# Attention value accumulation carried across steps, with delayed low-part splits and reordered FFN convolutions in the hand-scheduled section

A Trainium2 kernel in Tile, reviewed for correctness before it was run.

## The reference

~~~python
import jax, jax.numpy as jnp
from jax import lax
import numpy as np
D_MODEL = 1024
BATCH = 1
SEQ = 1024
DEPTH = 1
HEAD_DIM = 64
W_FOX = (D_MODEL * 3 // 8) // HEAD_DIM * HEAD_DIM
N_HEADS_FOX = W_FOX // HEAD_DIM
CONV_CH = D_MODEL // 4
W_DIL = D_MODEL - W_FOX - CONV_CH
N_HEADS_DIL = W_DIL // HEAD_DIM
DILATION_PAIRS = ((128, 1), (512, 4), (2048, 16))
CONV_K = 31
FFN_CONV_K = 3
D_FF = ((8 * D_MODEL // 3 + 127) // 128) * 128
Q_BLOCK = 128
EPS = 1e-6
OFF_QA = 0
OFF_KA = OFF_QA + W_FOX
OFF_VA = OFF_KA + W_FOX
OFF_FA = OFF_VA + W_FOX
OFF_QB = OFF_FA + N_HEADS_FOX
OFF_KB = OFF_QB + W_DIL
OFF_VB = OFF_KB + W_DIL
OFF_GV = OFF_VB + W_DIL
OFF_GG = OFF_GV + CONV_CH
N_IN = OFF_GG + CONV_CH
kernel_name = 'hybrid_fox_dilated_conformer_convffn'
def rmsnorm(x, g):
    xf = x.astype(jnp.float32)
    y = xf * lax.rsqrt(jnp.mean(xf * xf, axis=-1, keepdims=True) + EPS)
    return (y * g.astype(jnp.float32)).astype(x.dtype)
def layernorm(x, g, b):
    xf = x.astype(jnp.float32)
    mu = jnp.mean(xf, axis=-1, keepdims=True)
    xc = xf - mu
    y = xc * lax.rsqrt(jnp.mean(xc * xc, axis=-1, keepdims=True) + EPS)
    return (y * g.astype(jnp.float32) + b.astype(jnp.float32)).astype(x.dtype)
def causal_dwconv(x, w, b):
    k, c = w.shape
    y = lax.conv_general_dilated(x, w[:, None, :].astype(x.dtype), window_strides=(1,),
                                 padding=[(k - 1, 0)], dimension_numbers=('NWC', 'WIO', 'NWC'),
                                 feature_group_count=c)
    return y + b.astype(x.dtype)
def forgetting_attention(q, k, v, log_f):
    B, S, H, Dh = q.shape
    nb = S // Q_BLOCK
    c = jnp.cumsum(log_f, axis=1)
    c_k = jnp.transpose(c, (0, 2, 1))[:, :, None, :]
    qb = q.reshape(B, nb, Q_BLOCK, H, Dh).swapaxes(0, 1)
    cb = c.reshape(B, nb, Q_BLOCK, H).swapaxes(0, 1)
    kpos = jnp.arange(S)
    scale = Dh ** -0.5
    def block(args):
        qi, ci, i = args
        s = jnp.einsum('bqhd,bkhd->bhqk', qi, k, preferred_element_type=jnp.float32) * scale
        s = s + jnp.transpose(ci, (0, 2, 1))[..., None] - c_k
        qpos = i * Q_BLOCK + jnp.arange(Q_BLOCK)
        s = jnp.where(kpos[None, :] <= qpos[:, None], s, -jnp.inf)
        p = jax.nn.softmax(s, axis=-1)
        return jnp.einsum('bhqk,bkhd->bqhd', p.astype(v.dtype), v)
    o = lax.map(block, (qb, cb, jnp.arange(nb)))
    return o.swapaxes(0, 1).reshape(B, S, H, Dh)
def dilated_branch(q, k, v, window, dilation):
    B, S, H, Dh = q.shape
    blk = window // dilation
    span = blk * dilation
    sp = -(-S // span) * span
    nb = sp // span
    pad = ((0, 0), (0, sp - S), (0, 0), (0, 0))
    def strided(t):
        return jnp.pad(t, pad).reshape(B, nb, blk, dilation, H, Dh)
    qs, ks, vs = strided(q), strided(k), strided(v)
    def with_prev(t):
        prev = jnp.concatenate([jnp.zeros_like(t[:, :1]), t[:, :-1]], axis=1)
        return jnp.concatenate([prev, t], axis=2)
    kc, vc = with_prev(ks), with_prev(vs)
    s = jnp.einsum('bnqrhd,bnkrhd->bnrhqk', qs, kc, preferred_element_type=jnp.float32) * (Dh ** -0.5)
    qi = blk + jnp.arange(blk)
    ki = jnp.arange(2 * blk)
    delta = qi[:, None] - ki[None, :]
    band = (delta >= 0) & (delta <= blk)
    first = (jnp.arange(nb) == 0)[:, None, None] & (ki < blk)[None, None, :]
    valid = band[None] & ~first
    s = jnp.where(valid[None, :, None, None], s, -jnp.inf)
    m = jnp.max(s, axis=-1, keepdims=True)
    e = jnp.exp(s - m)
    l = jnp.sum(e, axis=-1)
    num = jnp.einsum('bnrhqk,bnkrhd->bnqrhd', e.astype(v.dtype), vc,
                     preferred_element_type=jnp.float32)
    num = num.reshape(B, sp, H, Dh)[:, :S]
    def to_seq(t):
        return jnp.transpose(t, (0, 1, 4, 2, 3)).reshape(B, sp, H)[:, :S]
    return num, to_seq(m[..., 0]), to_seq(l)
def dilated_mixture(q, k, v):
    parts = [dilated_branch(q, k, v, w, d) for (w, d) in DILATION_PAIRS]
    m_all = parts[0][1]
    for _, m, _ in parts[1:]:
        m_all = jnp.maximum(m_all, m)
    num = 0.0
    den = 0.0
    for n_p, m_p, l_p in parts:
        a = jnp.exp(m_p - m_all)
        num = num + a[..., None] * n_p
        den = den + a * l_p
    return (num / den[..., None]).astype(q.dtype)
def setup_inputs(seed: int = 0) -> dict:
    key = jax.random.key(seed)
    ks = jax.random.split(key, 20)
    f32 = jnp.float32
    def nrm(k, shape, scale):
        return jax.random.normal(k, shape, f32) * scale
    return {
        'x': nrm(ks[0], (BATCH, SEQ, D_MODEL), 1.0),
        'ln1_g': 1.0 + nrm(ks[1], (DEPTH, D_MODEL), 0.02),
        'w_in': nrm(ks[2], (DEPTH, D_MODEL, N_IN), D_MODEL ** -0.5),
        'b_forget': jax.random.uniform(ks[3], (DEPTH, N_HEADS_FOX), f32, 1.0, 4.0),
        'g_out_fox': 1.0 + nrm(ks[4], (DEPTH, W_FOX), 0.02),
        'g_out_dil': 1.0 + nrm(ks[5], (DEPTH, W_DIL), 0.02),
        'conv_w': nrm(ks[6], (DEPTH, CONV_K, CONV_CH), CONV_K ** -0.5),
        'conv_b': nrm(ks[7], (DEPTH, CONV_CH), 0.02),
        'cnorm_g': 1.0 + nrm(ks[8], (DEPTH, CONV_CH), 0.02),
        'cnorm_b': nrm(ks[9], (DEPTH, CONV_CH), 0.02),
        'w_o': nrm(ks[10], (DEPTH, D_MODEL, D_MODEL), D_MODEL ** -0.5),
        'ln2_g': 1.0 + nrm(ks[11], (DEPTH, D_MODEL), 0.02),
        'w_up': nrm(ks[12], (DEPTH, D_MODEL, 2 * D_FF), D_MODEL ** -0.5),
        'ffn_conv_w': nrm(ks[13], (DEPTH, FFN_CONV_K, 2 * D_FF), FFN_CONV_K ** -0.5),
        'ffn_conv_b': nrm(ks[14], (DEPTH, 2 * D_FF), 0.02),
        'w_down': nrm(ks[15], (DEPTH, D_FF, D_MODEL), D_FF ** -0.5),
        'g_final': 1.0 + nrm(ks[16], (D_MODEL,), 0.02),
    }
def reference(x, ln1_g, w_in, b_forget, g_out_fox, g_out_dil, conv_w, conv_b, cnorm_g, cnorm_b,
              w_o, ln2_g, w_up, ffn_conv_w, ffn_conv_b, w_down, g_final):
    B, S, _ = x.shape
    for l in range(DEPTH):
        h = rmsnorm(x, ln1_g[l])
        p = jnp.einsum('bsd,dn->bsn', h, w_in[l])
        qa = p[..., OFF_QA:OFF_KA].reshape(B, S, N_HEADS_FOX, HEAD_DIM)
        ka = p[..., OFF_KA:OFF_VA].reshape(B, S, N_HEADS_FOX, HEAD_DIM)
        va = p[..., OFF_VA:OFF_FA].reshape(B, S, N_HEADS_FOX, HEAD_DIM)
        log_f = jax.nn.log_sigmoid(p[..., OFF_FA:OFF_QB].astype(jnp.float32)
                                   + b_forget[l].astype(jnp.float32))
        ya = forgetting_attention(qa, ka, va, log_f).reshape(B, S, W_FOX)
        ya = rmsnorm(ya, g_out_fox[l])
        qb = p[..., OFF_QB:OFF_KB].reshape(B, S, N_HEADS_DIL, HEAD_DIM)
        kb = p[..., OFF_KB:OFF_VB].reshape(B, S, N_HEADS_DIL, HEAD_DIM)
        vb = p[..., OFF_VB:OFF_GV].reshape(B, S, N_HEADS_DIL, HEAD_DIM)
        yb = dilated_mixture(qb, kb, vb).reshape(B, S, W_DIL)
        yb = rmsnorm(yb, g_out_dil[l])
        yc = p[..., OFF_GV:OFF_GG] * jax.nn.sigmoid(p[..., OFF_GG:N_IN])
        yc = causal_dwconv(yc, conv_w[l], conv_b[l])
        yc = jax.nn.silu(layernorm(yc, cnorm_g[l], cnorm_b[l]))
        y = jnp.concatenate([ya, yb, yc], axis=-1)
        x = x + jnp.einsum('bsd,de->bse', y, w_o[l])
        h2 = rmsnorm(x, ln2_g[l])
        u = jnp.einsum('bsd,df->bsf', h2, w_up[l])
        u = causal_dwconv(u, ffn_conv_w[l], ffn_conv_b[l])
        hidden = jax.nn.silu(u[..., :D_FF]) * u[..., D_FF:]
        x = x + jnp.einsum('bsf,fd->bsd', hidden, w_down[l])
    return rmsnorm(x, g_final)
_first_inputs = setup_inputs
def setup_inputs(seed=0):
    import zlib
    import numpy as np
    out = dict(_first_inputs(seed))
    spreads = {}
    factors = {'g_out_fox': 5.617,
     'g_out_dil': 5.144,
     'conv_b': 5.781,
     'cnorm_g': 8.0,
     'cnorm_b': 8.0,
     'ln2_g': 4.691,
     'ffn_conv_b': 4.942,
     'g_final': 2.862}
    for name, (base, spread) in spreads.items():
        noise = np.random.default_rng([zlib.crc32(name.encode()), seed]).standard_normal(out[name].shape)
        drawn = base * np.exp(spread * noise) if base else spread * noise
        out[name] = __import__('jax').numpy.asarray(drawn.astype(out[name].dtype))
    for name, factor in factors.items():
        out[name] = (out[name] * factor).astype(out[name].dtype)
    return out
_narrow_inputs = setup_inputs
def setup_inputs(seed=0):
    out = dict(_narrow_inputs(seed))
    wider = {'g_out_fox': 3.61, 'g_out_dil': 3.62, 'cnorm_g': 4.6, 'cnorm_b': 4.33, 'g_final': 3.23}
    for name, times in wider.items():
        mean = out[name].mean()
        out[name] = (mean + times * (out[name] - mean)).astype(out[name].dtype)
    return out
_drawn_inputs = setup_inputs
def setup_inputs(seed=0):
    import zlib
    import numpy as np
    out = dict(_drawn_inputs(seed))
    spreads = {}
    factors = {}
    for name, (base, spread) in spreads.items():
        noise = np.random.default_rng([zlib.crc32(name.encode()), seed]).standard_normal(out[name].shape)
        drawn = base * np.exp(spread * noise) if base else spread * noise
        out[name] = __import__('jax').numpy.asarray(drawn.astype(out[name].dtype))
    for name, factor in factors.items():
        out[name] = (out[name] * factor).astype(out[name].dtype)
    return out
~~~

## The kernel before

This version passed the check below.

Parts that the change does not touch are left out, as marked.

~~~python
from itertools import chain
from contextlib import ExitStack, nullcontext
import concourse.bass as bass
import concourse.tile as tile
from concourse import mybir
from concourse._compat import with_exitstack
F32 = mybir.dt.float32
F32R = mybir.dt.float32r
BF16 = mybir.dt.bfloat16
AF = mybir.ActivationFunctionType
ALU = mybir.AluOpType
PSUM = bass.MemoryType.PSUM
P = 128
S = 1024
D = 1024
DT = D // P
NT = S // P
HALF = 512
NFOX = 6
NPAIR = 3
DFF = 2816
NFF = DFF // P
EPS = 1e-6
BIG = 1e30
WS = (2, 2, 0.6, 2, 0.6, 2, 0.6, 2)
WT = (1.4, 1.0, 1.8, 1.4, 1.4, 1.4, 2.2, 0.2)
TOTAL = sum(WS) + sum((n // 2 + 1) * w for n, w in enumerate(WT))
AHEAD = (3, 1, 1), 2
F1 = (9, 12, 14, 18, 21, 23, 27, 30)
F3 = (2, 4, 6, 14, 1, 6, 10)
FE = (0, 6, 6, 5)
ORD = (1, 6, 7, 5, 4, 2, 3)
UORD = (1, 6, 5, 3, 2, 7, 4)
PARTS = ((0, 1, 2), (3, 4, 5), (6, 7, 8))
NPR = sum(len(g) for g in PARTS)
LAST = 2 * NPR
NL = NFF - LAST
C_LN1, C_LN2, C_GF, C_GFOX, C_GDIL = 0, 8, 16, 24, 27
C_CB, C_CNG, C_CNB, C_CW = 30, 32, 34, 36
C_FW = C_CW + 62
C_FB = C_FW + 3 * 44
C_BF = C_FB + 44
N_PAR = C_BF + NFOX
@with_exitstack
def hybrid_trunk(ctx: ExitStack, tc: tile.TileContext, xT, par, win, wvf, wo, wup, wdn,
                 tri, ident, dtab, outT):
    nc = tc.nc
    V, A, G, T = nc.vector, nc.scalar, nc.gpsimd, nc.tensor
    cp = ctx.enter_context(tc.tile_pool(name="cp", bufs=1))
    wp = ctx.enter_context(tc.tile_pool(name="wp", bufs=4))
    ap_ = ctx.enter_context(tc.tile_pool(name="ap", bufs=16))
    dram = ctx.enter_context(tc.tile_pool(name="dram", bufs=1, space=bass.MemoryType.DRAM))
    A.preload_act_table_set("natural_log_exp_and_others")
    prm = cp.tile([P, N_PAR], F32, name="prm")
    onf = cp.tile([P, P], F32, name="onf")
    V.memset(onf, 1.0)
    epst = cp.tile([P, 1], F32, name="epst")
# ... lines 58 to 62 left out
    def act_tile(name, dt=F32R):
        return ap_.tile([P, S], dt, tag="act", name=name, bufs=16)
    def pair_tile(name, shape=None, dt=F32R):
        return ap_.tile(shape or [P, S], dt, tag="pair", name=name, bufs=8)
    def load_w(src, kt, name, hi_eng=None):
        with tc.high_priority():
            raw = wp.tile([P, 4, P], F32, tag="raw", name=f"raw_{name}", bufs=2)
            nc.sync.dma_start(raw[:, 0:kt, :], src)
            hi = wp.tile([P, 4, P], F32R, tag="wh", name=f"wh_{name}", bufs=3)
            lo = wp.tile([P, 4, P], F32R, tag="wl", name=f"wl_{name}", bufs=3)
# ... lines 73 to 80 left out
    def load_chunk(src, kt, name, **kw):
# ... lines 82 to 85 left out
        return w
    def mm3(ps, w, x, sl, first, last, **kw):
        wh, wl = w
        xh, xl = x
# ... lines 90 to 92 left out
    def mm_gen(ps, ws, xs, sl):
        n = len(ws)
        for i in range(n):
            mm3(ps, ws[i], xs[i], sl, i == 0, i == n - 1)
            yield
    def drain(gen):
        for _ in gen:
            pass
# ... lines 101 to 112 left out
    HS = [slice(0, HALF), slice(HALF, S)]
    xh_ = [[], []]
    def X(e, i, sl=slice(0, HALF)):
        return xh_[i][e // 2][:, e % 2, sl]
    YORD = (6, 7, 0, 1, 2, 3, 4, 5)
    with ExitStack() as cb_:
        bp = cb_.enter_context(tc.tile_pool(name="bp", bufs=1))
        g1c = bp.tile([P, DT], F32, name="g1c")
        A.dma_start(g1c, par[:, C_LN1:C_LN1 + DT])
        A.dma_start(prm, par)
        idf = bp.tile([P, P], F32, name="idf")
        A.dma_start(idf, ident)
        trf = bp.tile([P, P], F32, tag="tr", name="trf", bufs=1)
        A.dma_start(trf, tri)
        idb = [bp.tile([P, P], BF16, name=f"idb{r}") for r in range(2)]
        mkb = [bp.tile([P, P], BF16, name=f"mkb{r}") for r in range(2)]
        ps1 = cb_.enter_context(tc.tile_pool(name="ps1", bufs=2, space=PSUM))
        def sp_tile(name, shape=None, dt=F32):
            return bp.tile(shape or [P, S], dt, tag="sp", name=name, bufs=6)
        def y_tile(name):
            return bp.tile([P, S], F32, tag="y", name=name, bufs=4)
        def mm_ps(name):
            return ps1.tile([P, HALF], F32, tag="mm", name=name, bufs=2)
        def s_ps(name):
            return ps1.tile([P, HALF], F32, tag="sc", name=name, bufs=5)
        def pt_ps(name):
            return ps1.tile([P, HALF], F32, tag="sc", name=name, bufs=5)
        def half_rsqrt(out, ps, n_mean, name):
            v = bp.tile([P, HALF], F32, tag="ph", name=f"{name}v", bufs=2)
            t = bp.tile([P, HALF], F32, tag="pl", name=f"{name}t", bufs=2)
# ... lines 143 to 145 left out
        acc = bp.tile([P, S], F32, tag="cbA", name="xacc", bufs=1)
# ... lines 147 to 149 left out
        for k in range(DT):
# ... lines 151 to 169 left out
            else:
                if k % 2 == 1:
                    sq = bp.tile([P, 2, S], F32, tag="VS", name=f"sq{k}", bufs=3)
                A.activation(sq[:, k % 2], xr, AF.Square)
                V.tensor_add(acc, acc, sq[:, k % 2])
        r1b = cp.tile([P, S], F32, tag="rb", name="r1b", bufs=1)
# ... lines 176 to 184 left out
        r1c = bp.tile([P, NT], F32, name="r1c")
# ... lines 186 to 208 left out
        def conv_taps(c):
# ... lines 210 to 212 left out
            for d in range(1, 31):
                V.scalar_tensor_tensor(y[:, d:], u[:, 0:S - d], col(wc + 30 - d), y[:, d:],
                                       op0=ALU.mult, op1=ALU.add)
                yield
        def between(gen, taps, every):
            for n, x in enumerate(gen):
                if n % every == every - 1:
# ... lines 220 to 230 left out
        fg = bp.tile([P, NT, NFOX], F32, name="fg")
        VS = [bp.tile([P, NT, 4, 64], F32R, tag="VS", name=f"VS{p}", bufs=3) for p in range(NPAIR)]
        gate_mul(0)
        taps = conv_taps(0)
        for t in range(NT):
# ... lines 236 to 242 left out
            vf = bp.tile([P, 390], F32, tag="ev", name=f"vf{t}", bufs=2)
# ... lines 244 to 251 left out
        def proj_q(pr, out):
            QH, QL = pair_tile(f"QH{pr}"), pair_tile(f"QL{pr}")
            out["Q"] = (QH, QL)
            w = load_chunk(win[pr if pr < 3 else pr + 3], 8, f"wq{pr}")
            for i in range(2):
                ps = mm_ps(f"qps{pr}_{i}")
                yield from mm_gen(ps, w, xs, HS[i])
                qs = bp.tile([P, HALF], F32, tag="ev", name=f"qs{pr}_{i}", bufs=2)
# ... lines 260 to 263 left out
        def proj_k(pr, out):
            KH, KL = pair_tile(f"KH{pr}"), pair_tile(f"KL{pr}")
            out["K"] = (KH, KL)
            w = load_chunk(win[pr + 3 if pr < 3 else pr + 6], 8, f"wk{pr}")
            for i in range(2):
# ... lines 269 to 273 left out
                ks = bp.tile([P, HALF], F32, tag="ev", name=f"ks{pr}_{i}", bufs=2)
# ... lines 275 to 278 left out
        def proj_v(pr, out):
            VSp = bp.tile([P, NT, 4, 64], F32R, tag="VS", name=f"VS{pr}", bufs=3)
# ... lines 281 to 291 left out
            for i in range(2):
                ps = mm_ps(f"vtps{pr}_{i}")
                yield from mm_gen(ps, w, xs, HS[i])
                vs = bp.tile([P, HALF], F32, tag="ev", name=f"vs{pr}_{i}", bufs=2)
                V.tensor_mul(vs, ps, r1b[:, HS[i]])
                if i == 1:
                    turn_v(0, vss[0])
                vss.append(vs)
            out["late"] = lambda: turn_v(1, vss[1])
        def proj(pr, out):
            yield from proj_q(pr, out)
# ... lines 303 to 307 left out
        def attention(pr, a, bias, fox, y, ahead):
            (QH, QL), (KH, KL), VSp = a["Q"], a["K"], a["V"]
            steps = [(i, h) for i in range(NT // 2) for h in range(2)]
            ws, todo = {}, []
            den = [bp.tile([P, 8], F32, tag="den", name=f"den{pr}_{f}", bufs=3) for f in range(2)]
            def scores(qi):
                nk = P * (qi + 1)
                qsl = slice(P * qi, nk)
                heads = [(h, slice(64 * h, 64 * h + 64)) for h in range(2)]
                mn = [None, None]
                for h, _ in heads:
                    ws[qi, h] = sp_tile(f"w{pr}_{qi}_{h}")
                for c0 in range(0, nk, HALF):
                    m = min(HALF, nk - c0)
                    ks = slice(c0, c0 + m)
                    nm = f"{pr}_{qi}_{c0}"
                    ps = [s_ps(f"s{nm}_{h}") for h in range(2)]
                    diag = fox and c0 + m == nk
                    terms = ((QH, KH), (QL, KH), (QH, KL))
                    for n, (q, k) in enumerate(terms):
                        for h, ro in heads:
                            T.matmul(ps[h][:, 0:m], lhsT=q[ro, qsl], rhs=k[ro, ks],
                                     start=n == 0, stop=n == 2 and not diag)
                    if diag:
                        for r in range(2):
                            for h, ro in heads:
                                T.matmul(ps[h][:, m - P:m], lhsT=mkb[r][ro], rhs=idb[r][ro],
                                         start=False, stop=r == 1)
                    for h, _ in heads:
                        m2 = bp.tile([P, 1], F32, tag="mn", name=f"mn{nm}_{h}", bufs=8)
                        b = bias[h][:, ks] if fox else bias[h][:, S - nk + c0:S - nk + c0 + m]
                        V.tensor_tensor_reduce(out=ws[qi, h][:, ks], in0=ps[h][:, 0:m], in1=b, scale=1.0,
                                               scalar=3.0e38 if mn[h] is None else mn[h],
                                               op0=ALU.add, op1=ALU.min, accum_out=m2)
                        mn[h] = m2
# ... lines 343 to 347 left out
            def sums(f):
# ... lines 349 to 351 left out
                row = bp.tile([8, P], F32, tag="tr", name=f"row{pr}_{f}", bufs=1)
                A.copy(row, tp[0:8, 0:P])
                nc.sync.dma_start(rdd[pr][f], row)
            def divide(i):
                r = bp.tile([P, 256], F32, tag="rdb", name=f"rdb{pr}_{i}", bufs=1)
# ... lines 357 to 360 left out
                yi = y[:, 256 * i:256 * i + 256]
                return lambda: V.tensor_mul(yi, yi, r)
            def turn(i, h, m):
                nm = f"{pr}_{i}_{h}_{m}"
                blocks = [(2 * m, 0), (2 * m, 1), (2 * m + 1, 0), (2 * m + 1, 1)]
                if m == i:
                    blocks.pop(2)
                pt = pt_ps(f"pt{nm}")
                for b, (kt, j) in enumerate(blocks):
                    T.transpose(pt[:, P * b:P * b + P], ws[2 * i + j, h][:, P * kt:P * kt + P], idf)
                w = P * len(blocks)
                ph = bp.tile([P, HALF], F32R, tag="ph", name=f"ph{nm}", bufs=2)
                pl = bp.tile([P, HALF], F32R, tag="pl", name=f"pl{nm}", bufs=2)
                A.copy(ph[:, 0:w], pt[:, 0:w])
                V.tensor_sub(pl[:, 0:w], pt[:, 0:w], ph[:, 0:w].bitcast(F32))
                return ph, pl
            def values(i, h, m, av, phl):
                for kk in range(2):
                    kt = 2 * m + kk
                    vt = VSp[:, kt, 2 * h:2 * h + 2, :].rearrange("p f d -> p (f d)")
                    full = m < i or kk == 0
                    o = av[:, 0:256] if full else av[:, P:256]
                    r = slice(256 * kk, 256 * kk + 256 if full else 384)
                    T.matmul(o, lhsT=vt, rhs=phl[0][:, r], start=kt == 0, stop=False)
                    T.matmul(o, lhsT=vt, rhs=phl[1][:, r], start=False, stop=kt == 2 * i + 1)
            yield from scores(0)
            yield from scores(1)
            for i, h in steps:
                ro = slice(64 * h, 64 * h + 64)
                rx = slice(64 - 64 * h, 128 - 64 * h)
                if i < NT // 2 - 1 and pr >= 2:
                    yield from scores(2 * i + 2 + h)
                av = ps1.tile([P, 256], F32, tag="av", name=f"av{pr}_{i}_{h}", bufs=1)
                prev = None
                if (i % 2, h) == (1, 0):
                    sums(i // 2)
                if (i % 2, h) == (1, 1):
                    todo.append(divide(i - 1))
                for m in range(i + 1):
                    cur = turn(i, h, m)
                    yield WT[2 * i + h]
                    if (i, h, m) == AHEAD[0]:
                        yield from ahead()
                    if prev is not None:
                        values(i, h, m - 1, av, prev)
                    prev = cur
                if i < NT // 2 - 1 and pr < 2:
                    yield from scores(2 * i + 2 + h)
                values(i, h, i, av, prev)
                tmp = bp.tile([P, 256], F32, tag="yt", name=f"yt{pr}_{i}_{h}", bufs=1)
                with tc.high_priority():
                    A.copy(tmp[ro], av[rx])
                    V.tensor_add(y[ro, 256 * i:256 * i + 256], av[ro], tmp[ro])
                if (i % 2, h) == (1, 1):
                    todo.pop()()
                    divide(i)()
                    a.get("half", lambda i: None)(i // 2)
        def mix(main, fill, units):
            due = 0.0
            for weight in main:
                due += weight * units / TOTAL
                while due >= 1:
                    due -= 1
                    next(fill, None)
        at = {pr: {} for pr in range(6)}
        r2b_ = []
        def small(name):
            return bp.tile([P, NT * NFOX], F32, name=name)
# ... lines 429 to 443 left out
        def decay_sums():
# ... lines 445 to 456 left out
            ct = bp.tile([nn, P], F32, name="ct")
            V.tensor_copy(ct, ctp[0:nn, 0:P])
            cd = dram.tile([NT, NFOX, P], F32, name="cd")
            nc.sync.dma_start(cd.rearrange("t h s -> (t h) s"), ct)
            return cd
        def decay(h):
            t = cp.tile([P, S], F32, tag="rb2", name=f"cb{h}", bufs=1) if h % 2 else \
                bp.tile([P, S], F32, tag="cbA", name=f"cb{h}", bufs=1)
# ... lines 465 to 467 left out
        def conv_norm(i):
            q, both = [], []
            def add():
                both.append(bp.tile([P, HALF], F32, tag="ev", name=f"cs{i}", bufs=2))
# ... lines 472 to 478 left out
            def squares():
                for c in range(2):
                    q.append(bp.tile([P, HALF], F32, tag="ph" if c else "pl", name=f"cq{i}{c}", bufs=2))
                    A.activation(q[c], yc[c][:, HS[i]], AF.Square)
                G.tensor_add(q[0], q[0], q[1])
            def scale():
                ps = pt_ps(f"cvar{i}")
                colsum(ps, q[0])
                rb = bp.tile([P, HALF], F32, tag="ev", name=f"crb{i}", bufs=2)
# ... lines 488 to 490 left out
                if i:
                    for c in range(2):
                        A.activation(yc[c], yc[c], AF.Silu, scale=col(C_CNG + c), bias=col(C_CNB + c))
                    ln_exp_set()
            return add, center, squares, scale
        def group_norm(ys, i, name):
            q = [bp.tile([P, HALF], F32, tag=("pl", "ph")[c % 2], name=f"{name}q{i}{c}", bufs=2)
# ... lines 498 to 504 left out
            rb = bp.tile([P, HALF], F32, tag="ev", name=f"{name}r{i}", bufs=2)
# ... lines 506 to 510 left out
        def split(dst, src, g=None, halves=(0, 1)):
            for i in halves:
                t = ap_.tile([P, 2, HALF], F32R, tag="act", name=f"y{dst}_{i}", bufs=16)
# ... lines 514 to 533 left out
        rdd = [[dram.tile([8, P], F32, name=f"rdd{pr}_{f}") for f in range(2)] for pr in range(6)]
        ycd = [dram.tile([P, S], F32, name=f"ycd{c}") for c in range(2)]
# ... lines 536 to 539 left out
        st = {}
        def after(gen, acts):
            for n, _ in enumerate(gen):
                yield
# ... lines 544 to 549 left out
        def fill3():
            acc = cp.tile([P, S], F32, tag="rb2", name="rfacc", bufs=1)
            def squares(c, *hs):
                for h in hs:
                    q = acc[:, h] if c == 0 else bp.tile([P, HALF], F32, tag="ev", name=f"rfq{h.start}{c}", bufs=2)
# ... lines 555 to 557 left out
            def norm(i):
                ps = pt_ps(f"rfps{i}")
                colsum(ps, acc[:, HS[i]])
                rb = bp.tile([P, HALF], F32, tag="ev", name=f"rf{i}", bufs=2)
# ... lines 562 to 567 left out
            yield from after(proj_v(4, at[4]), {F3[4]: lambda: squares(1, b), F3[5]: lambda: squares(2, b),
                                                F3[6]: lambda: norm(1)})
            yield from proj_k(4, at[4])
        def last_fill():
            for part in range(2):
                for e in range(DT):
                    yield from out(e, 0, part)
                    if part:
                        acc = r2b_[0][:, HS[0]]
                        q = bp.tile([P, HALF], F32, tag="ev", name=f"xq{e}", bufs=2) if e else acc
# ... lines 578 to 580 left out
                    elif e == 0:
                        r2b_.append(cp.tile([P, S], F32, tag="rb", name="r2b", bufs=1))
# ... lines 583 to 586 left out
        def start(pr):
            fox = pr < 3
            y = cp.tile([P, S], F32, tag="rb2", name="y4", bufs=1) if pr == 4 else y_tile(f"y{pr}")
            (yf if fox else yd).append(y)
            if fox:
                bias = [decay(2 * pr), decay(2 * pr + 1)]
            else:
                if pr == 3:
                    st["tab"] = bp.tile([P, S], F32, tag="cbA", name="dil_tab", bufs=1)
                    nc.sync.dma_start(st["tab"], dtab)
                bias = [st["tab"]] * 2
            def ahead():
                if pr < 5:
                    drain(fills[pr])
                    mains[pr + 1] = start(pr + 1)
                    for _ in range(AHEAD[1] if pr else 1):
                        yield next(mains[pr + 1])
            return attention(pr, at[pr], bias, fox, y, ahead)
        fills = [proj(1, at[1]), fill1(), proj(3, at[3]), fill3(), proj(5, at[5]), last_fill()]
        mains = {0: start(0)}
        def dil_half(i):
            group_norm(yd, i, "rd")
            for c in range(3):
                split(3 + c, yd[c], C_GDIL + c, [i])
        at[5]["half"] = dil_half
        for pr in range(6):
            mix(mains[pr] if pr else between(mains[pr], taps, 2), fills[pr], (30, 32, 49, 48, 48, 66)[pr])
# ... lines 614 to 635 left out
    fp = ctx.enter_context(tc.tile_pool(name="fp", bufs=1, reuse_waits="tile"))
    ps2 = ctx.enter_context(tc.tile_pool(name="ps2", bufs=8, space=PSUM, reuse_waits="tile"))
    def bank(name):
        return ps2.tile([P, HALF], F32, tag="up", name=name, bufs=8)
    def cb_tile(name, shape=None, dt=F32):
        return fp.tile(shape or [P, 2, HALF], dt, tag="cb", name=name, bufs=12)
    def x_tile(name):
        return fp.tile([P, 2, HALF], F32, tag="x", name=name, bufs=4)
    def ur_tile(name, shape=None):
        return fp.tile(shape or [P, S], F32, tag="ur", name=name, bufs=2)
    ring = []
    START = "RwwwwRw"
    def raw_tile(name, shape=None):
        ring.append(START[len(ring)] if len(ring) < len(START) else ring[-7])
        if ring[-1] == "R":
            return wp.tile(shape or [P, 4, P], F32, tag="raw", name=name, bufs=2)
        return fp.tile(shape or [P, 4, P], F32, tag="rw2", name=name, bufs=5)
    tb = [x_tile(f"tb{k}") for k in range(4)]
    sq2 = ur_tile("sq2", [P, 2, HALF])
    r2vt = cp.tile([P, 2, HALF], F32, tag="rb2", name="r2vt", bufs=1)
    comb = {}
    def half_pair(name, pool, dt=F32):
        if pool == "a":
            return ap_.tile([P, 2, HALF], dt, tag="act", name=name, bufs=16)
        return cb_tile(name, None, dt)
    def comb_split(b, k, src):
        t = comb[b, k] = half_pair(f"{b}_{k}", place[b, k], F32R)
        A.copy(t[:, 0, :], src)
        V.tensor_sub(t[:, 1, :], src, t[:, 0, :].bitcast(F32))
    def wsum(j, src=None, n=4):
        if src is None:
            src = {11: wup[j][:, 0:4], 12: wup[j][:, 4:8],
                   21: wup[NFF + j][:, 0:4], 22: wup[NFF + j][:, 4:8]}
        def tile_(name):
            return raw_tile(f"{name}_{j}")[:, 0:n]
        def block(b):
            t = tile_(f"a{b}")
            nc.sync.dma_start(t, src[b])
            return t
        with tc.high_priority():
            a11, a21, a22 = block(11), block(21), block(22)
            s1 = tile_("s1")
# ... lines 678 to 685 left out
    PROD = {1: "b11", 2: "b21", 3: "b22", 4: "t4", 5: "t1", 6: "t2", 7: "t3"}
    FULL = slice(0, HALF)
    wcount = [0]
    def wsplit(j, n, t, nk=4, eng=G):
        with tc.high_priority():
            wcount[0] += 1
            pool, tag, b = (fp, "x", 1) if wcount[0] % 4 == 0 else (wp, "", 3)
            hi = pool.tile([P, 4, P], F32R, tag=f"{tag}wh", name=f"wh{j}_{n}", bufs=b)[:, 0:nk]
            lo = pool.tile([P, 4, P], F32R, tag=f"{tag}wl", name=f"wl{j}_{n}", bufs=b)[:, 0:nk]
            A.copy(hi, t)
            eng.tensor_sub(lo, t, hi.bitcast(F32))
        return [(hi[:, k, :], lo[:, k, :]) for k in range(nk)]
    def prod(ps, n, w, x=None, first=True, **kw):
        x = x or [comb[PROD[n], k] for k in range(4)]
        x = [(t[:, 0, :], t[:, 1, :]) for t in x]
        for k in range(len(w)):
            mm3(ps, w[k], x[k], FULL, first and k == 0, k == len(w) - 1, **kw)
    free = {"a": 0, "c": 0}
    place = {(b, k): "c" if b in ("t2", "t3", "t4") else "a" for b in PROD.values() for k in range(4)}
    def slot_tile(name, shape, dt=F32):
        pool = max(free, key=lambda p: free[p])
        assert free[pool] > 0
        free[pool] -= 1
        if pool == "a":
            return ap_.tile(shape, dt, tag="act", name=name, bufs=16), pool
        return cb_tile(name, shape, dt), pool
    td = [dram.tile([P, 7, HALF], F32, tag=f"td{p}", name=f"td{p}") for p in range(NPR)]
    hd = [dram.tile([P, S], F32, tag=f"hd{p}", name=f"hd{p}") for p in range(NL)]
    def up(j, then):
        ws = wsum(j)
        urg, urv = ur_tile(f"urg{j}"), ur_tile(f"urv{j}")
        sc = cp.tile([P, 2, HALF], F32, tag="rb2", name=f"sc{j}", bufs=1)
        u1, u2 = sc[:, 0, :], sc[:, 1, :]
        h0, h1, g0, g1 = urv[:, HS[0]], urv[:, HS[1]], urg[:, HS[0]], urg[:, HS[1]]
        M = {}
        rules = [
            (1, (), lambda: A.copy(u1, M[1])),
            (2, (0,), lambda: V.tensor_add(g0, M[2], u1)),
            (6, (0,), lambda: V.tensor_add(u2, M[6], u1)),
            (5, (2,), lambda: V.tensor_add(h1, M[5], u2)),
            (3, (3,), lambda: V.tensor_add(g1, M[3], h1)),
            (7, (2,), lambda: V.tensor_add(h0, M[7], u2)),
            (5, (4, 5), lambda: V.tensor_add(h1, M[5], h0)),
            (4, (6,), lambda: V.tensor_sub(h0, h0, M[4])),
        ]
        done = set()
        def evict():
            for n, (m, need, f) in enumerate(rules):
                if n not in done and m in M and done.issuperset(need):
                    f()
                    done.add(n)
        for n in UORD:
            w = wsplit(j, n, ws[n])
            M[n] = bank(f"m{n}_{j}")
            prod(M[n], n, w)
# ... lines 741 to 744 left out
    cvs = {}
    def conv_first(j, ur, cc, v):
        wc = C_FW + 3 * (NFF * v + j)
        A.activation(cc, ur, AF.Identity, scale=col(wc + 2), bias=col(C_FB + NFF * v + j))
    def conv_tap(j, ur, cc, v, d):
        wc = C_FW + 3 * (NFF * v + j)
        V.scalar_tensor_tensor(cc[:, d:], ur[:, 0:S - d], col(wc + 2 - d), cc[:, d:],
                               op0=ALU.mult, op1=ALU.add)
    def cg_tile(j):
        return cp.tile([P, S], F32, tag="rb", name=f"cg{j}", bufs=1)
    def cv_tile(j):
        cvs[j] = x_tile(f"cv{j}")
        return cvs[j].rearrange("p i s -> p (i s)")
    def store(j):
        if j >= LAST:
            return [lambda: nc.sync.dma_start(hd[j - LAST], cvs[j].rearrange("p i s -> p (i s)"))]
# ... lines 761 to 791 left out
    SORD = (1, 4, 6, 7, 5, 2, 3)
    FIRST, FRONT = 4, 3
    NP = len(SORD)
    ur, gated, tail = {}, {}, {}
    def after(j, n, new=None):
        urg, urv = ur[j]
        if n == 0:
# ... lines 799 to 814 left out
    def pipeline(n_last):
# ... lines 816 to 833 left out
        SRC = {1: 11, 4: 22, 6: "s2", 7: 21, 5: "s1", 2: 12, 3: "s4"}
# ... lines 835 to 838 left out
        def evict(j, k):
            if k == 0:
                M[j, "u1"] = cp.tile([P, HALF], F32, tag="rb2", name=f"u1_{j}", bufs=1)
# ... lines 842 to 870 left out
        for j in range(FIRST, n_last):
            nxt = j + 1 < n_last
            for k, n in enumerate(SORD):
# ... lines 874 to 880 left out
                else:
                    prod(M[j, "A"], n, hl[g], first=n == 1, skip_group_check=True)
                if k:
                    evict(j, k - 1)
                elif j > FIRST:
                    evict(j - 1, 6)
                if nxt and k == 0:
                    load(j + 1, 11)
                    load(j + 1, 21)
                    load(j + 1, 22)
                if nxt and k == 3:
                    wsums(j + 1, 1)
                if nxt and k == 4:
                    wsums(j + 1, 2)
                if nxt and k == 5:
                    load(j + 1, 12)
                    wsums(j + 1, 3)
                prep(g + FRONT)
                if k < 4:
                    after(j - 1, k + 1)
                if k >= 4 and tail.get(j - 1):
                    tail[j - 1].pop(0)()
                if k == 6:
                    after(j, 0)
                    if nxt:
                        wsums(j + 1, 4)
        evict(n_last - 1, 6)
        for n in range(1, 5):
            after(n_last - 1, n)
        for f in tail[n_last - 1]:
            f()
    hc = {}
    jobs = [(g, n, p) for g in range(len(PARTS)) for n in ORD for p in PARTS[g]]
    loaded = {}
    def feed():
        while jobs and sum(free.values()):
            g, n, p = jobs.pop(0)
            i = ORD.index(n)
            c = (i + 1) // 2
            if (p, c) not in loaded:
                t = loaded[p, c] = x_tile(f"tr{p}_{c}")
                if c:
                    nc.sync.dma_start(t, td[p][:, 2 * c - 1:2 * c + 1, :])
# ... lines 924 to 927 left out
            hc[p, n] = t, pool
            A.copy(t[:, 0, :], src)
            (V if (i + p) % 3 else G).tensor_sub(t[:, 1, :], src, t[:, 0, :].bitcast(F32))
    def release(n):
        for k in range(4):
            free[place[PROD[n], k]] += 1
        feed()
    HT = ((0, 0), (1, 0), (0, 1), (1, 1), (2, 0), (2, 1), (3, 0), (3, 1))
    slots = [("o", e, 0) for e in range(DT)] + [(j, i, q) for j, i in HT for q in range(4)]
    pro = pipeline(NFF - 1)
    LATE = [slots.index(s) for s in ((1, 0, 3), (3, 0, 2), (3, 0, 3))]
    raws, ws_, ps_, gone = {}, {}, {}, set()
    acc2 = r2b[:, HS[1]]
    g1 = [half_pair(f"g1_{k}", "c") for k in range(4)]
    b11, b21 = [[tb[k][:, r, :] for k in range(4)] for r in range(2)]
    b12, b22 = [[g1[k][:, r, :] for k in range(4)] for r in range(2)]
    def slot_load(s):
        j, i, q = slots[s]
        src = wo[i][:, 4:8] if j == "o" else wup[j + NFF * (q % 2)][:, 4 * (q // 2):4 * (q // 2) + 4]
        raws[s] = raw_tile(f"d{s}")
        nc.sync.dma_start(raws[s], src)
    def slot_prep(s):
        ws_[s] = wsplit("s", s, raws.pop(s), eng=G if s < 11 or s % 4 == 3 else V)
    def slot_mm(s):
        j, i, q = slots[s]
        w = ws_.pop(s)
        if j == "o":
            ps_[s] = bank(f"o{i}")
            prod(ps_[s], 0, w, x=y_last)
# ... lines 957 to 959 left out
        else:
            prod(ps_[j, q % 2], 5 if q < 2 else 3, w, first=False, skip_group_check=True)
    def slot_evict(s):
        j, i, q = slots[s]
# ... lines 964 to 971 left out
        if (i, q) == (0, 2):
            ur[j] = [cp.tile([P, S], F32, tag=t, name=f"ur{j}{t}", bufs=1) for t in ("rb2", "rb")] if j == 1 else                 [ur_tile(f"ur{j}_{c}") for c in range(2)]
        u = ur[j][q - 2][:, HS[i]]
        if i == 0:
            A.copy(u, ps_[j, q])
            V.tensor_add(u, ps_[j, q - 2], u)
            return 1
        A.copy(u, ps_[j, q - 2])
        return 0
    def scaled(dst, e, i):
        V.scalar_tensor_tensor(dst, X(e, i), col(C_LN2 + e), r2b[:, HS[i]], op0=ALU.mult, op1=ALU.mult)
    def jobs_():
# ... lines 984 to 988 left out
                yield 0, 2, f
        def norm():
            ps = bank("r2ps1")
            colsum(ps, acc2, r2vt[:, 1, :])
            rsqrt(r2b[:, HS[1]], ps, D, r2vt[:, 0, :], r2vt[:, 1, :])
        yield 9, 4, norm
        for k in range(4):
            def f(k=k):
                scaled(b12[k], k, 1)
                V.tensor_sub(b12[k], b12[k], b11[k])
                comb_split("t1", k, b12[k])
            yield 0, 3, f
        for k in range(4):
            def f(k=k):
                scaled(b22[k], 4 + k, 1)
                comb_split("b22", k, b22[k])
            yield 0, 2, f
        yield LATE[0] + 1, 1, lambda: slot_evict(LATE[0])
        def combos(k):
            V.tensor_sub(b22[k], b22[k], b12[k])
            comb_split("t2", k, b22[k])
            yield 2
            V.tensor_sub(b11[k], b22[k], b11[k])
            comb_split("t3", k, b11[k])
            yield 2
            V.tensor_sub(b21[k], b22[k], b21[k])
            comb_split("t4", k, b21[k])
            yield 2
        def conv(j, new=None):
            for n in range(5):
                after(j, n, new)
                yield 2
        def stored(j):
            for f in tail[j]:
                f()
                yield 2
        def late():
            for s in LATE[1:]:
                slot_evict(s)
                yield 1
        def x_cg(j):
            return x_tile(f"cg{j}").rearrange("p i s -> p (i s)")
        for first, gen in ((0, combos(0)), (0, combos(1)), (21, conv(0, x_cg)), (0, combos(2)), (0, combos(3)),
                           (25, conv(1, x_cg)), (0, stored(1)), (32, conv(2)), (35, late()), (35, pro_steps())):
            while True:
                got = []
                def f(gen=gen, got=got):
                    got.append(next(gen, None))
                    return got[0]
                yield first, None, f
                if got[0] is None:
                    break
    def pro_steps():
        for n in range(5):
            next(pro)
            yield 1
    def spread():
        todo = jobs_()
        job = next(todo)
        for s in range(FRONT):
            slot_load(s)
        for s in range(FRONT):
            slot_prep(s)
            slot_load(s + FRONT)
        units = 0
        def work(units):
            nonlocal job
            while units > 0 and job and job[0] <= s:
                u = job[2]()
                units -= (job[1] if job[1] is not None else u) or 0
                job = next(todo, None)
            return units
        for s in range(len(slots)):
            units = min(units, 2) + 4
            if slots[s][0] == 3 and slots[s][1]:
                while LATE[-1] not in gone:
                    work(1)
            slot_mm(s)
            if s and s - 1 not in LATE:
                units -= slot_evict(s - 1)
            if 3 <= s < 2 + DT - 1:
                V.tensor_add(acc2, acc2, sq2[:, (s - 2) % 2])
                units -= 1
            n = s + FRONT
            if n < len(slots):
                slot_prep(n)
                units -= n >= 11 and n % 4 != 3
                if n + FRONT < len(slots):
                    slot_load(n + FRONT)
            else:
                units = work(99)
                assert job is None
                next(pro)
            units = work(units)
        assert job is None
        slot_evict(len(slots) - 1)
        after(FIRST - 1, 0)
        drain(pro)
    with tc.manual_schedule(engines={nc.vector.engine, nc.scalar.engine, nc.gpsimd.engine}):
        spread()
    ur_last = up(NFF - 1, release)
    us_ = [cp.tile([P, 2, HALF], F32, tag="rb2", name="u2_0", bufs=1)]
    for g, prs in enumerate(PARTS):
        nk = len(prs)
        k0 = 2 * prs[0]
        for m in range(4):
            ka, kb = slice(k0, k0 + nk), slice(k0 + nk, k0 + 2 * nk)
            ws = wsum(f"d{g}_{m}", {11: wdn[m][:, ka], 12: wdn[m][:, kb],
                                    21: wdn[m + 4][:, ka], 22: wdn[m + 4][:, kb]}, nk)
            if (g, m) == (0, 1):
                gate(NFF - 1, *ur_last)
                ln_exp_set()
                us_.append(ur_tile("u2_1", [P, 2, HALF]))
            u2 = us_[m // 2][:, m % 2, :]
            c11, c12, c21, c22 = [X(m + 4 * r, i) for r in range(2) for i in range(2)]
            for n in ORD:
                w = wsplit(f"d{g}_{m}", n, ws[n], nk)
                ps = bank(f"d{n}_{g}_{m}")
                prod(ps, n, w, x=[hc[p, n][0] for p in prs])
                with tc.high_priority():
                    if n == 1 and g == 0:
                        A.copy(u2, ps)
                    for c in {1: (c11, u2), 2: (c11,), 3: (c12,), 4: (), 5: (c12, c22), 6: (u2,), 7: (c21, c22)}[n]:
                        if (n, g) != (1, 0) or c is not u2:
                            V.tensor_add(c, ps, c)
                    if n == 4:
# ... lines 1115 to 1123 left out
    for j in range(NL):
        raw = x_tile(f"hr{j}").rearrange("p i s -> p (i s)")
        nc.sync.dma_start(raw, hd[j])
        hh, hl = (slot_tile(f"h{n}{j}", [P, S], F32R)[0] for n in "hl")
        hlast.append((hh, hl))
        for h in HS:
            A.copy(hh[:, h], raw[:, h])
            V.tensor_sub(hl[:, h], raw[:, h], hh[:, h].bitcast(F32))
    wl_ = []
    for e in range(DT):
        wt = slot_tile(f"wl{e}", [P, 2, 4, P], F32R)[0]
        raw = raw_tile(f"rl{e}")[:, 0:NL]
        nc.sync.dma_start(raw, wdn[e][:, LAST:NFF, :])
        A.copy(wt[:, 0, 0:NL], raw)
        V.tensor_sub(wt[:, 1, 0:NL], raw, wt[:, 0, 0:NL].bitcast(F32))
        wl_.append([(wt[:, 0, k, :], wt[:, 1, k, :]) for k in range(NL)])
    QW, QN = 256, S // 256
    def half_of(q):
        c = QW * q % HALF
        return QW * q // HALF, slice(c, c + QW)
    def finish(q, fa, sq):
        qsl = slice(QW * q, QW * q + QW)
        hsl = half_of(q)
        ps = bank(f"fps{q}")
# ... lines 1148 to 1150 left out
        for g in range(2):
            o = slot_tile(f"fo{q}_{g}", [P, 4, QW])[0]
            for e4 in range(4):
                x_ = X(4 * g + e4, *hsl)
                if e4 < 3 - (g and q == QN - 1):
                    V.scalar_tensor_tensor(o[:, e4, :], x_, col(C_GF + 4 * g + e4), rf_,
                                           op0=ALU.mult, op1=ALU.mult)
                else:
                    G.tensor_mul(o[:, e4, :], x_, rf_)
            nc.sync.dma_start(outT[4 * g:4 * g + 4, :, qsl].rearrange("e p s -> p e s"), o)
    todo = None
    free.update(a=12, c=8)
    for q in range(QN):
        qsl = slice(QW * q, QW * q + QW)
        fa = slot_tile(f"fa{q}", [P, 4, QW])[0]
        fs = slot_tile(f"fs{q}", [P, 4, QW])[0]
# ... lines 1167 to 1192 left out
def kernel(x, ln1_g, w_in, b_forget, g_out_fox, g_out_dil, conv_w, conv_b, cnorm_g, cnorm_b,
# ... lines 1194 to 1233 left out
    aps = {k: nc.dram_tensor(f"in_{k}", v.shape, F32, kind="ExternalInput").ap() for k, v in ins.items()}
    aps["outT"] = nc.dram_tensor("outT", (DT, P, S), F32, kind="ExternalOutput").ap()
# ... lines 1236 to 1240 left out
~~~

## The change

The change keeps the engines busier in two places. In attention, both head halves of a query block share one PSUM bank as `avs`. The value matmuls of the last key block, and the evacuation after them, are emitted behind the next step's transposes, so the PE does not wait for the hi/lo split. In the hand-scheduled FFN opening, the low part of each split is emitted one split later, so the Vector engine does not wait for ScalarE's copy. The convolutions of blocks 0 to 2 are cut into value, gate and end parts, of which `conv_value(0)` and `conv_gate(0)` take turns with the operand combinations, and the weight splits from slot 11 on all go to Vector.

~~~diff
--- before.py
+++ after.py
@@ -382,17 +382,28 @@
                     o = av[:, 0:256] if full else av[:, P:256]
                     r = slice(256 * kk, 256 * kk + 256 if full else 384)
                     T.matmul(o, lhsT=vt, rhs=phl[0][:, r], start=kt == 0, stop=False)
                     T.matmul(o, lhsT=vt, rhs=phl[1][:, r], start=False, stop=kt == 2 * i + 1)
+            def finish(i, h, m, av, phl):
+                values(i, h, m, av, phl)
+                if m < i:
+                    return
+                ro = slice(64 * h, 64 * h + 64)
+                rx = slice(64 - 64 * h, 128 - 64 * h)
+                tmp = bp.tile([P, 256], F32, tag="yt", name=f"yt{pr}_{i}_{h}", bufs=1)
+                with tc.high_priority():
+                    A.copy(tmp[ro], av[rx])
+                    V.tensor_add(y[ro, 256 * i:256 * i + 256], av[ro], tmp[ro])
+                if (i % 2, h) == (1, 1):
+                    todo.pop()()
+                    divide(i)()
+                    a.get("half", lambda i: None)(i // 2)
             yield from scores(0)
             yield from scores(1)
+            prev = None
             for i, h in steps:
-                ro = slice(64 * h, 64 * h + 64)
-                rx = slice(64 - 64 * h, 128 - 64 * h)
                 if i < NT // 2 - 1 and pr >= 2:
                     yield from scores(2 * i + 2 + h)
-                av = ps1.tile([P, 256], F32, tag="av", name=f"av{pr}_{i}_{h}", bufs=1)
-                prev = None
                 if (i % 2, h) == (1, 0):
                     sums(i // 2)
                 if (i % 2, h) == (1, 1):
                     todo.append(divide(i - 1))
@@ -401,21 +412,15 @@
                     yield WT[2 * i + h]
                     if (i, h, m) == AHEAD[0]:
                         yield from ahead()
                     if prev is not None:
-                        values(i, h, m - 1, av, prev)
-                    prev = cur
+                        finish(*prev)
+                    if m == h == 0:
+                        avs = ps1.tile([P, 2, 256], F32, tag="av", name=f"av{pr}_{i}", bufs=1)
+                    prev = i, h, m, avs[:, h], cur
                 if i < NT // 2 - 1 and pr < 2:
                     yield from scores(2 * i + 2 + h)
-                values(i, h, i, av, prev)
-                tmp = bp.tile([P, 256], F32, tag="yt", name=f"yt{pr}_{i}_{h}", bufs=1)
-                with tc.high_priority():
-                    A.copy(tmp[ro], av[rx])
-                    V.tensor_add(y[ro, 256 * i:256 * i + 256], av[ro], tmp[ro])
-                if (i % 2, h) == (1, 1):
-                    todo.pop()()
-                    divide(i)()
-                    a.get("half", lambda i: None)(i // 2)
+            finish(*prev)
         def mix(main, fill, units):
             due = 0.0
             for weight in main:
                 due += weight * units / TOTAL
@@ -657,12 +662,20 @@
     def half_pair(name, pool, dt=F32):
         if pool == "a":
             return ap_.tile([P, 2, HALF], dt, tag="act", name=name, bufs=16)
         return cb_tile(name, None, dt)
+    low = []
+    def comb_low():
+        if low:
+            low.pop()()
     def comb_split(b, k, src):
-        t = comb[b, k] = half_pair(f"{b}_{k}", place[b, k], F32R)
+        t = half_pair(f"{b}_{k}", place[b, k], F32R)
         A.copy(t[:, 0, :], src)
-        V.tensor_sub(t[:, 1, :], src, t[:, 0, :].bitcast(F32))
+        comb_low()
+        def f():
+            V.tensor_sub(t[:, 1, :], src, t[:, 0, :].bitcast(F32))
+            comb[b, k] = t
+        low.append(f)
     def wsum(j, src=None, n=4):
         if src is None:
             src = {11: wup[j][:, 0:4], 12: wup[j][:, 4:8],
                    21: wup[NFF + j][:, 0:4], 22: wup[NFF + j][:, 4:8]}
@@ -946,9 +959,9 @@
         src = wo[i][:, 4:8] if j == "o" else wup[j + NFF * (q % 2)][:, 4 * (q // 2):4 * (q // 2) + 4]
         raws[s] = raw_tile(f"d{s}")
         nc.sync.dma_start(raws[s], src)
     def slot_prep(s):
-        ws_[s] = wsplit("s", s, raws.pop(s), eng=G if s < 11 or s % 4 == 3 else V)
+        ws_[s] = wsplit("s", s, raws.pop(s), eng=G if s < 11 else V)
     def slot_mm(s):
         j, i, q = slots[s]
         w = ws_.pop(s)
         if j == "o":
@@ -991,8 +1004,9 @@
             ps = bank("r2ps1")
             colsum(ps, acc2, r2vt[:, 1, :])
             rsqrt(r2b[:, HS[1]], ps, D, r2vt[:, 0, :], r2vt[:, 1, :])
         yield 9, 4, norm
+        yield 0, 1, comb_low
         for k in range(4):
             def f(k=k):
                 scaled(b12[k], k, 1)
                 V.tensor_sub(b12[k], b12[k], b11[k])
@@ -1000,11 +1014,12 @@
             yield 0, 3, f
         for k in range(4):
             def f(k=k):
                 scaled(b22[k], 4 + k, 1)
+                if k == 3:
+                    slot_evict(LATE[0])
                 comb_split("b22", k, b22[k])
-            yield 0, 2, f
-        yield LATE[0] + 1, 1, lambda: slot_evict(LATE[0])
+            yield 0 if k < 3 else LATE[0] + 1, 2, f
         def combos(k):
             V.tensor_sub(b22[k], b22[k], b12[k])
             comb_split("t2", k, b22[k])
             yield 2
@@ -1013,24 +1028,52 @@
             yield 2
             V.tensor_sub(b21[k], b22[k], b21[k])
             comb_split("t4", k, b21[k])
             yield 2
-        def conv(j, new=None):
-            for n in range(5):
-                after(j, n, new)
+        def conv_value(j):
+            gated[j] = [None, cv_tile(j)]
+            conv_first(j, ur[j][1], gated[j][1], 1)
+            yield 0
+            for d in (1, 2):
+                conv_tap(j, ur[j][1], gated[j][1], 1, d)
                 yield 2
+        def conv_gate(j):
+            cg = gated[j][0] = x_tile(f"cg{j}").rearrange("p i s -> p (i s)")
+            conv_first(j, ur[j][0], cg, 0)
+            yield 0
+            for d in (1, 2):
+                conv_tap(j, ur[j][0], cg, 0, d)
+                yield 2
+            A.activation(cg, cg, AF.Silu)
+            yield 0
+        def conv_end(j):
+            cg, cv = gated[j]
+            V.tensor_mul(cv, cv, cg)
+            tail[j] = store(j)
+            yield 2
+        def turns(*gens):
+            gens = list(gens)
+            while gens:
+                for g in list(gens):
+                    u = next(g, None)
+                    if u is None:
+                        gens.remove(g)
+                    else:
+                        yield u
         def stored(j):
             for f in tail[j]:
                 f()
                 yield 2
         def late():
+            comb_low()
             for s in LATE[1:]:
                 slot_evict(s)
                 yield 1
-        def x_cg(j):
-            return x_tile(f"cg{j}").rearrange("p i s -> p (i s)")
-        for first, gen in ((0, combos(0)), (0, combos(1)), (21, conv(0, x_cg)), (0, combos(2)), (0, combos(3)),
-                           (25, conv(1, x_cg)), (0, stored(1)), (32, conv(2)), (35, late()), (35, pro_steps())):
+        for first, gens in ((0, [combos(0)]), (0, [combos(1)]), (21, [conv_value(0), combos(2)]),
+                            (0, [conv_gate(0), combos(3)]), (24, [conv_value(1), conv_end(0)]),
+                            (24, [conv_gate(1)]), (32, [conv_value(2), conv_end(1)]), (32, [conv_gate(2), stored(1)]),
+                            (0, [conv_end(2)]), (35, [late()]), (35, [pro_steps()])):
+            gen = turns(*gens)
             while True:
                 got = []
                 def f(gen=gen, got=got):
                     got.append(next(gen, None))
@@ -1071,9 +1114,9 @@
                 units -= 1
             n = s + FRONT
             if n < len(slots):
                 slot_prep(n)
-                units -= n >= 11 and n % 4 != 3
+                units -= n >= 11
                 if n + FRONT < len(slots):
                     slot_load(n + FRONT)
             else:
                 units = work(99)
~~~

## The check

The check is the build for the chip, then a run in the instruction-level simulator with its race detector on. The run must end, and the outputs must be finite and agree with the reference within bounds. The ways it can end:

A. it passes
B. a data race: two accesses to the same memory (SBUF, PSUM or DRAM) that nothing orders, a PSUM bank conflict among them
C. a semaphore race: a wait that different increments can meet, or an increment or clear that is not ordered with a wait and can change what the wait sees
D. deadlock or hang: instructions wait on each other for ever, whether the build finds the cycle, the simulator stops, or the run times out
E. NaN or inf turns up in an output or on the way
F. wrong values: finite, but they differ from the reference by more than the check allows
G. a read of memory that was never written or still holds another tile's data, or an access out of bounds
H. the build refuses the kernel: no space, an operand or instruction that the hardware rules do not allow, or a check of the builder such as low-precision accumulation
I. the chip stops the program with an error

## The review, before the run

**Attention, PSUM.** `avs` is [P, 2, 256] fp32, which is 2 KiB and one bank. `mm` 2 + `sc` 5 + `av` 1 is still 8 banks. `start=kt==0` of h=1 clears the written-bits of the whole bank (the Trainium skill, "PSUM — Partial Sum Buffer"). By then `finish(*prev)` has issued every h=0 matmul. Same-bank accesses of two engines within a tile are serialized, so the h=0 evacuation also comes first. Safe.

**Attention, order.** `avs` is allocated after `finish(*prev)`, so the single slot turns over cleanly. `prev` plus `cur` need two `ph`/`pl` slots, and there are two. `todo.pop()` for (1,1) runs in step (2,0), before (3,1) appends. `dil_half(0)` now comes about 27 fill units into pair 5. The second part of `last_fill` should start near unit 32, taking four units per `out`. Safe.

**Delayed low parts, data.** Each pending `f` reads a source that is not overwritten before the next `comb_split`: t2 from `b22[k]`, t3 from `b11[k]`, t4 from `b21[k]`. `comb[b, k]` is set only when `f` runs, so every flush must precede its product:
- b21,3 is flushed by the explicit `comb_low` at slot 9.
- t1,3 is flushed by b22,0 at about slot 14.
- b22,3 is flushed by the first step of `combos(0)` at about slot 17, one slot before product 3 needs it.

**`cb` and `ur` slots.** `cb` has 12 slots for 4 `g1` tiles and 12 t tiles. The last four t tiles take `g1_0` to `g1_3`, each free in time. `ur2_1` needs `ur0_0`, whose last tap is at about slot 27, just before the eviction at 28. Safe.

**`x` slots, the place that deserves the least trust.** Tag `x` has `bufs=4`, all taken first by `tb0` to `tb3`. `b11[k]` and `b21[k]` are views of `tb[k]`, so a pending t4,k low part keeps `tb[k]` alive. t4,0, t4,1 and t4,2 are flushed by the next `combos`. Nothing splits after `combos(3)`, so t4,3 waits for the `comb_low()` in `late()`, behind `conv_gate(2)` and `conv_end(2)`. `tb3` is held all that time.

First writes in code order:
- `cv0` takes `tb0`, `cg0` takes `tb1`, `cv1` takes `tb2`.
- `cg1` takes the slot of `cg0`, free after `conv_end(0)`.
- `cv2` finds `cv0`, `cv1`, `cg1` and `tb3` live. Its `conv_first` on ScalarE waits for the multiply of `conv_end(1)`. That multiply precedes the taps of `cv2` on Vector, so this resolves.
- `cg2` now comes from `x_tile`; the old `conv(2)` took no gate tile from `x_cg`. Live are `cv0`, `cv1`, `cv2` and `tb3`: four of four.

The group is `[conv_gate(2), stored(1)]`. `turns` emits: `conv_first` of `cg2` (ScalarE), first function of `tail[1]`, first tap of `cg2` (Vector), second function of `tail[1]`, and so on.

The body of `store` is not shown. `stored` charges 2 units per function. That matches Vector work, because `conv_first` and Silu on ScalarE are charged 0. The pipeline pops `tail` one function at a time at k = 4, 5, 6, so an odd block very likely has two or three. In-place combinations of the pair would touch both `cv0` and `cv1` until the last.

`manual_schedule` fixes the order of Vector, ScalarE and GpSimd. So the first tap of `cg2` waits for `conv_first`, which waits for an `x` slot. The slots of `cv0` and `cv1` free only after a later Vector function. `cv2` frees later still, and `tb3` frees after the Vector subtract in `late()`. That is a cycle, which the build reports.

It could escape if `tail[1]` holds one function, if that work runs on GpSimd, or if the first function ends all use of `cv0` or `cv1`. Before the change `tb3` was free after `combos(3)`, and `stored(1)` came before `conv(2)`.

**Numerics.** The arithmetic is unchanged, and moving splits from GpSimd to Vector is the same subtraction.

Chances: A 33, B 2, C 1, D 55, E 1, F 3, G 1, H 4, I 0.

Forecast: D.

## The result

The version deadlocked.

~~~text
DeadlockException: Deadlock detected!
Tile a11_5_6793 (needed by I-6794, InstDMACopy from kernel.py::833) is waiting for a slot of tag 'raw' of pool 'wp' (bufs=2); all of that tag's slots are held by a11_4_6711, a22_4_6715.
Tile cg2_6655 (needed by I-6656, InstActivation from kernel.py::761) is waiting for a slot of tag 'x' of pool 'fp' (bufs=4); all of that tag's slots are held by cv0_6358, cv1_6547, cv2_6614, tb3_5764.
If the tiles on a line above must be live at the same time, raise bufs= for their tag or give some of them another tag.
  line 1279, in kernel: with tile.TileContext(nc) as tc:
~~~

## The repair

A later version passed the same check. Against the failing version:

~~~diff
--- before.py
+++ after.py
@@ -1040,44 +1040,44 @@
             cg = gated[j][0] = x_tile(f"cg{j}").rearrange("p i s -> p (i s)")
             conv_first(j, ur[j][0], cg, 0)
             yield 0
             for d in (1, 2):
                 conv_tap(j, ur[j][0], cg, 0, d)
                 yield 2
             A.activation(cg, cg, AF.Silu)
             yield 0
         def conv_end(j):
+            comb_low()
             cg, cv = gated[j]
             V.tensor_mul(cv, cv, cg)
             tail[j] = store(j)
             yield 2
         def turns(*gens):
             gens = list(gens)
             while gens:
                 for g in list(gens):
                     u = next(g, None)
                     if u is None:
                         gens.remove(g)
                     else:
                         yield u
         def stored(j):
             for f in tail[j]:
                 f()
                 yield 2
         def late():
-            comb_low()
             for s in LATE[1:]:
                 slot_evict(s)
                 yield 1
         for first, gens in ((0, [combos(0)]), (0, [combos(1)]), (21, [conv_value(0), combos(2)]),
                             (0, [conv_gate(0), combos(3)]), (24, [conv_value(1), conv_end(0)]),
-                            (24, [conv_gate(1)]), (32, [conv_value(2), conv_end(1)]), (32, [conv_gate(2), stored(1)]),
-                            (0, [conv_end(2)]), (35, [late()]), (35, [pro_steps()])):
+                            (24, [conv_gate(1)]), (25, [conv_end(1)]), (0, [stored(1)]), (32, [conv_value(2)]),
+                            (32, [conv_gate(2)]), (34, [conv_end(2)]), (35, [late()]), (35, [pro_steps()])):
             gen = turns(*gens)
             while True:
                 got = []
                 def f(gen=gen, got=got):
                     got.append(next(gen, None))
                     return got[0]
                 yield first, None, f
                 if got[0] is None:
                     break
~~~

## Which parts matter

Each of these was run through the same check:

- only the part of the repair at lines 1049 to 1049 (from `cg, cv = gated[j]`) of the failing version: deadlocked, as before
- only the part of the repair at lines 1073 to 1074 (from `(24, [conv_gate(1)]), (32, [conv_value(2), conv_end(1)]), (32, [conv_g`) of the failing version: deadlocked, as before
- the repair without its part at lines 1067 to 1067 (from `comb_low()`) of the failing version: passed the check
- the repair without its part at lines 1073 to 1074 (from `(24, [conv_gate(1)]), (32, [conv_value(2), conv_end(1)]), (32, [conv_g`) of the failing version: deadlocked, as before

## Why

**The fault.** Tag `x` has four slots (`bufs=4`), and the new order asks for a fifth live tile.

Two parts of the change combine. The delayed split leaves the last subtract of `comb_split("t4", k, b21[k])` for k=3 pending. It reads `b21[3]`, a view of `tb3`, and no later `comb_split` follows `combos(3)`. Only the `comb_low()` in `late()` runs it. The new job list then puts `conv_value(2)` ahead of `stored(1)`, pairs `conv_gate(2)` with `stored(1)`, and gives block 2 a gate tile from `x_tile`.

**Order at the wait.** In code order the holders come first: `tb3`, `cv0`, `cv1`, `cv2`. Next comes the waiter, the first write of `cg2` by `conv_first` on ScalarE (I-6656). Every release comes later:
- `tb3` is released by the subtract in `late()`. On Vector that stands behind the taps of `cg2`.
- `cv2` is released after `conv_end(2)`, which multiplies by `cg2`.
- `cv0` and `cv1` are released by the functions in `tail[1]`. `turns` emits the first of these after `conv_first` of `cg2`, and the others behind taps of `cg2`.

`manual_schedule` covers Vector, ScalarE and GpSimd, so the taps cannot be overtaken. They wait for `cg2`, and `cg2` waits for a slot behind them. The tool names these four holders.

The `raw` line looks like a knock-on. Its tiles are numbered after I-6656, and `wsplit` reads its raw tile with `A.copy(hi, t)` on ScalarE, behind the stalled activation. No repair line touches that tag.

**The repair.** `comb_low()` in `conv_end` runs the t4,3 subtract at `conv_end(0)`, so `tb3` dies before block 1's gate. The new list finishes `conv_end(1)` and `stored(1)` before `conv_value(2)`, so `cv0` and `cv1` can go before `cv2` and `cg2` ask.

The runs show that both are needed: each alone deadlocks. Removing `comb_low()` from `late()` has no bearing, since the repair passes with that line kept. By then nothing is pending. This is a cure: lifetimes are shorter, `bufs` is unchanged, and no check is relaxed.

**What is not settled.** The printed lines do not explain why each half alone still fails.
- With the flush alone, `cg2` could take the slot of `cg1` after `conv_end(1)`.
- With the order alone, `tb3`, `cv2` and `cg2` make three of four, once `cv0` and `cv1` are stored.

Both results would follow if the functions of `store(1)`, whose body is left out, need two more `x` slots at once beside `cv0` and `cv1`. With the failing version's order they would find `cv2` and `cg2` there. With `tb3` held they would find one slot, not two. This is an inference, not run. The messages of the partial runs are not printed, and the pieces of the new job list were not tried separately.

## On a chip

Nothing reaches the chip: the tool message is a `DeadlockException` raised while the kernel is built. If the same order were built by hand with semaphores, the engines would wait on each other without end, which the Trainium skill ("Debugging Trainium Hangs") lists as a cause of hangs, an unsatisfiable set of waits; this was not run.

## The review in hindsight

The forecast was right, letter and place both. The deciding step was following the delayed closure as an owner of memory: "Nothing splits after `combos(3)`, so t4,3 waits for the `comb_low()` in `late()`". The count at `cg2` then gave "Live are `cv0`, `cv1`, `cv2` and `tb3`: four of four", the holders the tool printed. Noticing that `cg2` "now comes from `x_tile`" and that `turns` emits `conv_first` before the first function of `tail[1]` closed the cycle under the fixed engine order.

One flaw is real but small. The review modelled the left-out `store` functions as in-place Vector work that only holds `cv0` and `cv1`. On that model either half of the repair alone should have passed, and both runs deadlocked. Those functions, or other lines left out, probably take `x` slots as well. The body is not printed, so this could not be read off. The escapes that the review listed all rest on that body.

It also treated the flush of `tb3` and the place of `stored(1)` as a single cycle and did not say that both would have to move.

## What to carry to other kernels

When an operation is put off into a closure, every tile it reads stays live until the closure runs: find the last closure pushed and the line that finally runs it. When generators are interleaved under a fixed engine order, list the live tiles of each tag at every first write and, where every slot has a holder, check that some holder's last use does not stand behind the waiting write, or behind work that waits for it. If two changes each lengthen lifetimes on the same tag, undoing one may not be enough; here each half of the repair alone still deadlocked.
